# Windowed attention with sinks, gating, and two block-product matmul stages

A Trainium2 kernel in Tile, and a series of changes to it. Each change is traced through the code, then its result is given.

A front loop over `KC` builds the key and value products, after which `projections()` streams thirty groups of sixteen `mm3` steps, for the query pairs and the gates. A loop over 64 blocks (and three more to drain) interleaves those steps with `scores`, `turn` and `weigh`, while `chores` and `idle` hold small DVE and Activation items that are popped one at a time at fixed points of a block. In parallel, `sum_weights` builds sums of weight blocks in DRAM: an even step copies a block and an odd step adds a second one by an accumulating DMA. During this loop PE, SP, DVE, Activation and Pool run in the order in which the code issues them, and slots of a tag are reused once the last reader of the earlier tile has run. The later stages use the summed weights for the output projection and the gated embedding.

## The inputs

The reference program's inputs, by name, type and shape:

~~~text
x: float32 [1, 512, 2048]
p: float32 [1, 1, 512, 256]
norm_g: float32 [1, 2048]
final_g: float32 [2048]
rel_bias: float32 [32, 32]
swa_w_in: float32 [1, 2048, 4608]
swa_w_out: float32 [1, 2048, 2048]
swa_sinks: float32 [1, 32]
conv_w_in: float32 [0, 2048, 8192]
conv_kernel: float32 [0, 3, 2048]
conv_w_out: float32 [0, 2048, 2048]
ssm_w_in: float32 [0, 2048, 4096]
ssm_lam_re: float32 [0, 128, 64]
ssm_lam_im: float32 [0, 128, 64]
ssm_log_dt: float32 [0, 128]
ssm_b_re: float32 [0, 128, 64, 16]
ssm_b_im: float32 [0, 128, 64, 16]
ssm_c_re: float32 [0, 128, 16, 64]
ssm_c_im: float32 [0, 128, 16, 64]
ssm_d: float32 [0, 2048]
ssm_w_glu: float32 [0, 2048, 4096]
ssm_b_glu: float32 [0, 4096]
ssm_w_out: float32 [0, 2048, 2048]
fox_w_in: float32 [0, 2048, 8192]
fox_w_fg: float32 [0, 2048, 32]
fox_b_fg: float32 [0, 32]
fox_w_out: float32 [0, 2048, 2048]
ple_proj: float32 [1, 256, 2048]
ple_norm: float32 [1, 2048]
ple_gate: float32 [1, 2048, 2048]
~~~

## The kernel

This version passes the check below. Parts that the changes do not touch are left out, as marked.

~~~python
from contextlib import ExitStack
from functools import partial as partial_of
import numpy as np
import concourse.bass as bass
import concourse.tile as tile
from concourse import mybir
from concourse.masks import make_identity
from concourse._compat import with_exitstack
F32 = mybir.dt.float32
F32R = mybir.dt.float32r
AF = mybir.ActivationFunctionType
ALU = mybir.AluOpType
AX = mybir.AxisListType
PSUM = bass.MemoryType.PSUM
D = 2048
S = 512
P = 128
KC = D // P
NB = S // P
HEADS = 32
KVH = 4
HD = 64
PAIRS = HEADS // 2
HB = P // 2
GROUP = HEADS // KVH
QB = P // GROUP
TQ = 2 * QB
UNITS = S // TQ
KEYS = P + QB
BUCKETS = 32
MAX_DIST = 128
WINDOW = 128
PLE = 256
EPS = 1e-6
MASKED = -3.0e38
TOEP = 384
WARM = 24
XW = S + 1 + 768
def bucket_of(dist):
    exact = BUCKETS // 2
    d = np.maximum(dist, 1).astype(np.float32)
    large = exact + (
        np.log(d / exact) / np.log(MAX_DIST / exact) * (BUCKETS - exact)
    ).astype(np.int32)
    large = np.minimum(large, BUCKETS - 1)
    return np.where(dist < exact, dist, large).astype(np.int32)
@with_exitstack
def trunk_kernel(ctx: ExitStack, tc: tile.TileContext, a: dict):
    nc = tc.nc
    def pool(name, bufs=1, **kw):
        return ctx.enter_context(tc.tile_pool(name=name, bufs=bufs, **kw))
    ctx.enter_context(tc.manual_schedule(engines={mybir.EngineType.PE, mybir.EngineType.SP}))
    const = pool("const")
    psum = pool("psum", bufs=2, space=PSUM)
    banks_s = ExitStack()
    others = {"s": banks_s.enter_context(tc.tile_pool(name="psum_s", bufs=2, space=PSUM))}
    pn = const.tile([P, KC], F32, name="pn")
    whole = pool("whole", bufs=4)
    wpool = pool("wpool", bufs=3)
    acts = pool("acts", bufs=KC // 2)
    mid = ExitStack()
    more = mid.enter_context(tc.tile_pool(name="more", bufs=KC // 2))
    def quarter(name):
        return whole.tile([P, 4, S], F32, tag="quarter", name=name)
    def bank(name, tag):
        return others.get(tag, psum).tile([P, 512], F32, tag=tag, name=name)
    WE = 1024
    class Weights:
        def __init__(self, ahead):
            self.srcs, self.ahead, self.raw, self.made = [], ahead, [], []
            self.todo, self.asked, self.apart = [], 0, False
        def add(self, src):
            self.srcs.append(src)
        def load(self, upto):
            for i in range(len(self.raw), upto):
                self.raw.append(wpool.tile([P, WE], F32, tag="wraw", name=f"wraw{i}"))
                nc.sync.dma_start(self.raw[i], self.srcs[i])
        def _make(self, i):
            self.load(min(i + 2, len(self.srcs)))
            raw = self.raw[i]
            hi = wpool.tile([P, WE], F32R, tag="whi", name=f"whi{i}")
            lo = wpool.tile([P, WE], F32R, tag="wlo", name=f"wlo{i}")
            nc.scalar.copy(hi, raw)
            nc.vector.tensor_sub(lo, raw, hi.bitcast(F32))
            self.made.append(tuple(t.rearrange("p (k c) -> p k c", k=8) for t in (hi, lo)))
        def get(self, i):
            while self.asked <= min(i + self.ahead, len(self.srcs) - 1):
                self.todo.append(partial_of(self._make, self.asked))
                self.asked += 1
            while self.todo and not (self.apart and i < len(self.made)):
                self.todo.pop(0)()
            return self.made[i]
    W = Weights(ahead=2)
    def mm3(ps, sh, sl, mh, ml, first, last, more=False):
        nc.tensor.matmul(ps, sh, mh, start=first, stop=False, skip_group_check=more)
        nc.tensor.matmul(ps, sh, ml, start=False, stop=False, skip_group_check=more)
        nc.tensor.matmul(ps, sl, mh, start=False, stop=last, skip_group_check=more)
    sinkb = const.tile([P, KVH], F32, name="sinkb")
    ident = const.tile([P, P], F32, name="ident")
    make_identity(nc, ident)
    warm = const.tile([P, 1], F32, tag="one", name="warm")
    nc.vector.memset(warm, 1.0)
    nc.scalar.activation(warm, warm, AF.Sqrt)
    ones = nc.const_aps.tensor(1.0, [P, P], mybir.dt.bfloat16)
    warm_ps = bank("warm_ps", "o")
    for _ in range(WARM):
        nc.tensor.matmul(warm_ps[:, :P], ones, ones, start=True, stop=True)
    xh, xl = [], []
    q_ps = {t: bank(f"qps{t}", "p") for t in range(2)}
    blank = quarter("blank")[:, 0, : P // 2]
    nc.vector.memset(blank, 0.0)
    zeros = blank.bitcast(mybir.dt.bfloat16)
    row_of_ones = nc.const_aps.tensor(1.0, [P, S], mybir.dt.bfloat16)
    for t in range(2):
        nc.tensor.matmul(q_ps[t], zeros, row_of_ones, start=True, stop=False, skip_group_check=True)
    kt_ps = [bank(f"ktps{t}", "s") for t in range(2)]
    v_ps = [bank(f"vps{t}", "ttoo"[t]) for t in range(NB)]
    rstd1 = const.tile([P, NB], F32, name="rstd1")
    ssq1 = const.tile([P, NB], F32, tag="sums", name="ssq1")
    def run(gen):
        for _ in gen:
            pass
    def rsqrt_mean(out, ssq, n, nm):
        w = out.shape[-1]
        of = nm if w == 1 else "r"
        ms, rt, y, t = (
            const.tile([P, 1 if w == 1 else NB], F32, tag=f"{v}_{of}", name=f"{v}_{nm}")[:, :w]
# ... lines 128 to 139 left out
    kinds = [(kind, next(number[kind])) for kind in order]
    assert len(kinds) == 2 * PAIRS - 2
    for kind, c in kinds:
        for n in range(2):
            W.add(a["w_gate_in" if kind == "g" else "w_q"][c][:, n * WE : (n + 1) * WE])
    kvq = mid.enter_context(tc.tile_pool(name="kvq", bufs=1))
    rb = kvq.tile([P, S], F32, name="rb")
    pre = ExitStack()
    start_pool = pre.enter_context(tc.tile_pool(name="start", bufs=3))
    front = ExitStack()
    for k in range(KC):
        if k == 0:
            front.enter_context(
                tc.manual_schedule(engines={getattr(mybir.EngineType, v) for v in ("PE", "SP", "DVE", "Activation")})
            )
        if k == 2:
            front.close()
        both = start_pool.tile([P, 2 * 768], F32R, tag="w0s", name=f"w0s{k}")
        high_at, low_at = {512: 0, 0: 256, 256: 512}, {256: 768, 0: 1024, 512: 1280}
        def part_of(at, c, n=256):
            return both[:, at[c] : at[c] + n]
        def two_of(at):
            return both[:, min(at[0], at[256]) : max(at[0], at[256]) + 256].rearrange("p (n c) -> p n c", n=2)
        half = S // 2
        xw = start_pool.tile([P, XW], F32, tag="xw", name=f"xw{k}")
# ... lines 165 to 171 left out
        h = room.tile([P, S], F32R, tag="ah", name=f"xh{k}")
        l = room.tile([P, S], F32R, tag="al", name=f"xl{k}")
        h2, l2 = (v.rearrange("p (n c) -> p n c", n=2) for v in (h, l))
        def high(n=slice(0, 2)):
            nc.scalar.mul(h2[:, n], xr[:, n], g1)
        def low(n=slice(0, 2)):
            nc.vector.scalar_tensor_tensor(
                out=l2[:, n], in0=xr[:, n], scalar=g1, in1=h2[:, n].bitcast(F32), op0=ALU.mult, op1=ALU.subtract
            )
        def weights(c, n, cast):
            src = xw[:, w_at[c] : w_at[c] + n]
            to, rest = part_of(high_at, c, n), part_of(low_at, c) if n == 256 else two_of(low_at)[:, ::-1]
            cast(to, src)
            if n > 256:
                src, to = src.rearrange("p (n c) -> p n c", n=2), two_of(high_at)
            nc.vector.tensor_sub(rest, src, to.bitcast(F32))
# ... lines 188 to 226 left out
        for part in "hl" if f else "lh":
            for t in range(NB):
                c = slice(t * P, (t + 1) * P)
                if part == "h":
                    nc.tensor.matmul(v_ps[t], h[:, c], part_of(high_at, 256, 512), start=f, stop=e, skip_group_check=True)
                else:
                    nc.tensor.matmul(
                        v_ps[t][:, :256], l[:, c], part_of(high_at, 256), start=False, stop=False, skip_group_check=True
                    )
# ... lines 236 to 245 left out
        if k == 10:
            for h in range(GROUP):
                nc.sync.dma_start(sinkb[QB * h : QB * h + QB], a["sinks"][h].partition_broadcast(QB))
            nc.sync.dma_start(pn, a["ple_norm"])
    W.load(3)
    W.get(0)
    Q = {}
    def evac_q(c, ps, to=None):
        to = ps if to is None else to
        kv, u = divmod(c, 4)
        if u == 0:
            if kv % 2:
                tiles = [kvq.tile([P, 4 * S * 2], F32R, tag="q", name=f"q{kv}")]
            else:
                tiles = [quarter(f"q{kv}_{n}").rearrange("p k t -> p (k t)").bitcast(F32R) for n in range(2)]
            Q[kv] = [v.rearrange("p (s h q) -> p s h q", h=GROUP, q=QB) for v in tiles]
        halves = slice(0, 64), slice(64, 128)
        def scaled():
            nc.vector.scalar_tensor_tensor(out=to, in0=ps, scalar=HD ** -0.5, in1=rb, op0=ALU.mult, op1=ALU.mult)
        def split(low):
            n = S // len(Q[kv])
            for e in range(2):
                for part, of in enumerate(Q[kv]):
                    src = to[halves[e], part * n : (part + 1) * n].rearrange("p (s q) -> p s q", q=QB)
                    hi, lo = of[halves[e], :, 2 * u + e], of[halves[1 - e], :, 2 * u + e]
                    if low:
                        nc.vector.tensor_sub(lo, src, hi.bitcast(F32))
                    else:
                        nc.scalar.copy(hi, src)
        return scaled, partial_of(split, False), partial_of(split, True)
    during = ExitStack()
    during.enter_context(
        tc.manual_schedule(
            engines={getattr(mybir.EngineType, v) for v in ("PE", "SP", "DVE", "Activation", "Pool")}
# ... lines 280 to 285 left out
    kt = [kvq.tile([P, S], F32, name=f"kt{t}") for t in range(2)]
    K = {}
    def make_key(h):
        t, e = divmod(h, 2)
        k = K[h] = kvq.tile([P, S // QB, 2, QB], F32R, tag="k", name=f"k{h}", bufs=2)
        same = slice(64 * e, 64 * e + 64)
        def part(low):
            src = kt[t][same].rearrange("p (j k) -> p j k", k=QB)
            for o in (slice(0, 64), slice(64, 128)):
                if low:
                    nc.vector.tensor_sub(k[o, :, 1], src, k[same, :, 0].bitcast(F32))
                else:
                    nc.scalar.copy(k[o, :, 0], src)
        return partial_of(part, False), partial_of(part, True)
    heads = lambda v: v.rearrange("p (h d) -> p h d", h=KVH)
    V = [kvq.tile([P, KVH, 2, HD], F32R, name=f"V{t}") for t in range(NB)]
    def split(dst, v):
        return (
            lambda: nc.scalar.copy(dst[:, :, 0, :], heads(v)),
            lambda: nc.vector.tensor_sub(dst[:, :, 1, :], heads(v), dst[:, :, 0, :].bitcast(F32)),
        )
# ... lines 307 to 322 left out
    exact = BUCKETS // 2
    bk = bucket_of(np.arange(WINDOW))
    nc.gpsimd.tensor_copy(tvec[:, P - 1 : P - 1 + exact], relb[:, :exact])
    for b in range(exact, BUCKETS):
        d = np.nonzero(bk == b)[0]
        if len(d):
            lo, n = P - 1 + int(d.min()), len(d)
            nc.gpsimd.tensor_copy(tvec[:, lo : lo + n], relb[:, b : b + 1].to_broadcast([HEADS, n]))
    tdram = tc.dram_tile([HEADS, TOEP], F32, name="tdram")
    nc.gpsimd.dma_start(tdram, tvec)
    pre.close()
    banks_s.close()
    spsum = mid.enter_context(tc.tile_pool(name="psum_w", bufs=1, space=PSUM))
    apool = mid.enter_context(tc.tile_pool(name="attn", bufs=1, reuse_waits="tile"))
    U, T, PT, gates, biases = {}, {}, {}, {}, {}
    DV = apool.tile([P, NB - 1, 2, KVH * 2 * HD], F32R, name="DV")
    apool.tile([P, 8], F32, name="pad2")
    diffs = {"all": diffs_at.rearrange("p k t -> p (k t)")}
    def make_diff(n):
        w = KVH * HD
        v = values[0] if n == 3 else diffs["all"][:, 3 * S + (n - 1) * w : 3 * S + n * w]
        lower, upper = slice(0, HB), slice(HB, P)
        nc.gpsimd.tensor_sub(v[lower], values[n][lower], values[n - 1][lower])
        nc.gpsimd.tensor_sub(v[upper], values[n - 1][upper], values[n][upper])
        dst = diffs["all"][:, (n - 1) * S : n * S].bitcast(F32R)
        diffs[n] = split(dst.rearrange("p (h l d) -> p h l d", h=KVH, l=2), v)
    def spread_diff(n):
        src = diffs["all"][:, (n - 1) * S : n * S]
        for b in range(2):
            for o in range(2):
                nc.sync.dma_start(DV[HB * o : HB * o + HB, n - 1, b].bitcast(F32), src[HB * b : HB * b + HB])
    def first_chores(i, step):
        if step == 0 and i < NB - 1:
            make_diff(i + 1)
        if step and 1 <= i < NB:
            diffs[i][step - 1]()
        if step == 2 and 1 <= i - 1 < NB:
            spread_diff(i - 1)
        if step and 1 <= i - 2 < NB:
            split(V[i - 2], values[i - 2])[step - 1]()
    def load_bias(d):
        biases[d] = apool.tile([P, KEYS], F32, tag="bias", name=f"bias{d}", bufs=2)
        for h in range(GROUP):
            src = bass.AP(
                tensor=tdram.tensor, offset=tdram.offset + (GROUP * d + h) * TOEP + P - QB, ap=[[1, QB], [1, KEYS]]
            )
            nc.sync.dma_start(biases[d][QB * h : QB * h + QB], src)
    def scores(i):
        d, g = divmod(i, UNITS)
        if g == UNITS // 2 and d + 1 < KVH:
            load_bias(d + 1)
        of_keys = K[d].rearrange("p j l k -> p (j l k)")
        s_ps = spsum.tile([P, 2, S], F32, tag="w", name=f"s{i}")
        number = [min(2 * g + u + 1, GROUP + 1) * QB for u in range(2)]
        for u in range(2):
            first, n = max(2 * g + u - GROUP, 0), number[u]
            part, at = divmod(2 * g + u, S // QB // len(Q[d]))
            st = Q[d][part][:, at].rearrange("p h q -> p (h q)")
            nc.tensor.matmul(s_ps[:, u, : 2 * n], st, of_keys[:, first * 2 * QB : (first * QB + n) * 2], start=True, stop=True)
        W = KEYS + 2
        t = apool.tile([P, 2, W], F32, tag="t", name=f"t{i}", bufs=2)
        at = t[:, 0, 0:1]
        def two(of, stride, n):
            return bass.AP(tensor=at.tensor, offset=at.offset + of, ap=[at.ap[0], [stride, 2], [1, n]])
        def by_block(out, u, n):
            of = s_ps[:, u, : 2 * n].rearrange("p (j l k) -> p l j k", l=2, k=QB)
            return out.rearrange("p (j k) -> p j k", k=QB), of[:, 0], of[:, 1]
        late = QB if g >= P // TQ else 0
        seen = [t[:, 0, 0 : P + 1], t[:, 1, 1 + late : P + 2 + late] if late else t[:, 1, 0 : P + 1]]
        pr = [t[:, u, 1 + late * u : 1 + late * u + P] for u in range(2)]
        nc.gpsimd.tensor_copy(two(0, W + W - 1 if late else W, 1), sinkb[:, d : d + 1].unsqueeze(1).to_broadcast([P, 2, 1]))
        for u, n in enumerate(number):
            if n < P:
                nc.gpsimd.memset(t[:, u, 1 + n : 1 + P], -MASKED)
        yield
        bias = biases[d][:, ::-1]
        sm = apool.tile([P, 24], F32, tag="sm", name=f"sm{i}", bufs=4)
        if not late:
            for u, n in enumerate(number):
                blocks_of, high, low = by_block(t[:, u, 1 : 1 + n], u, n)
                nc.vector.tensor_add(blocks_of, high, bias[:, KEYS - n :].rearrange("p (j k) -> p j k", k=QB))
        else:
            x = t[:, :, 1 : 1 + KEYS].rearrange("p u (j k) -> p u j k", k=QB)
            of = s_ps[:, :, : 2 * KEYS].rearrange("p u (j l k) -> p u l j k", l=2, k=QB)
            spread = bias.rearrange("p (j k) -> p j k", k=QB).unsqueeze(1).to_broadcast([P, 2, KEYS // QB, QB])
            nc.vector.tensor_add(x, of[:, :, 0], spread)
        for u, n in enumerate(number):
            blocks_of, high, low = by_block(t[:, u, 1 : 1 + n], u, n)
            nc.vector.tensor_tensor_reduce(
                out=blocks_of, in0=low, in1=blocks_of, scale=-1.0, scalar=sinkb[:, d : d + 1], op0=ALU.add, op1=ALU.min,
                accum_out=sm[:, u : u + 1],
            )
        if late:
            nc.vector.tensor_tensor(
                out=two(1, W + P, QB), in0=t[:, :, 1 : 1 + QB], in1=t[:, :, 1 + P : 1 + KEYS], op=ALU.min
            )
        yield
# ... lines 420 to 425 left out
        T[i] = apool.tile([P, 2, P], F32, tag="pr", name=f"pr{i}", bufs=2)
        for u in range(2):
            out, src, w = T[i][:, u], pr[u], sm[:, 4 + u : 5 + u]
            ahead = 2 * (g + u) % GROUP * QB if late else 0
            if ahead == P // 2:
                out = out.rearrange("p (h k) -> p h k", h=2)[:, ::-1]
                nc.scalar.mul(out, src.rearrange("p (h k) -> p h k", h=2), w)
            else:
                nc.scalar.mul(out[:, ahead:], src[:, : P - ahead], w)
                if ahead:
                    nc.scalar.mul(out[:, :ahead], src[:, P - ahead :], w)
    def turn(i):
        d, g = divmod(i, UNITS)
        pr = T.pop(i)
        pt = bank(f"pt{i}", "t")[:, :256]
        for u in range(2):
            nc.tensor.transpose(pt[:, u * P : (u + 1) * P], pr[:, u, :], ident)
        j, part = divmod(i, 2)
        if part == 0:
            own = None
            if g >= P // TQ:
                own = apool.tile([P, 2, S], F32R, tag="own", name=f"own{j}")
            PT[j] = apool.tile([P, 2, S], F32R, tag="r", name=f"r{j}"), own
        r, own = PT[j]
        rh, rl = (r[:, l].rearrange("p (h t u q) -> p t u h q", h=GROUP, t=2, u=2)[:, part] for l in range(2))
        src = pt.rearrange("p (u h q) -> p u h q", u=2, h=GROUP)
        nc.scalar.copy(rh, src)
        nc.vector.tensor_sub(rl, src, rh.bitcast(F32))
        yield
        b = j % 2
        flat = lambda v, rows: v[rows].rearrange("p l (h t q) -> p t (l h) q", h=GROUP, t=2)[:, part]
        if own is not None:
            rows = slice(0, P) if b else slice(0, HB)
            sign = -1 if b else 1
            nc.gpsimd.affine_select(
                out=flat(own, rows), in_=flat(r, rows).bitcast(F32), pattern=[[0, 2 * GROUP], [sign, TQ]],
                compare_op=ALU.is_ge, fill=0.0, base=(-HB - 1 if b else 0) + sign * part * TQ, channel_multiplier=-sign,
            )
        yield
        if own is not None:
            here, there = slice(HB, P), slice(0, HB)
            if not b:
                here, there = there, here
            nc.scalar.copy(flat(own, there)[:, :GROUP], flat(own, here)[:, GROUP:].bitcast(F32))
    def weigh(j):
        kv, m = divmod(j, S // HB)
        n, b = divmod(m, 2)
        r, own = PT.pop(j)
        if m == 0:
            U[kv] = apool.tile([P, 4, S], F32, tag="u", name=f"u{kv}", bufs=2)
        out = bank(f"o{j}", "o")
        first = V[0 if n == 0 else n - 1 + b][:, kv]
        for low in range(2):
            nc.tensor.matmul(out, first, r[:, low], start=low == 0, stop=own is None and low == 1)
        yield
        if own is not None:
            nc.tensor.matmul(
                out, DV[:, n - 1, b, kv * 2 * HD : (kv + 1) * 2 * HD], own[:, 0], start=False, stop=True
            )
        yield
        ops = out.rearrange("p (u e q) -> p u e q", u=4, e=2)
        dst = U[kv][:, :, m * HB : (m + 1) * HB]
        lower, upper = slice(0, 64), slice(64, 128)
        tmp = [apool.tile([P, 4, HB], F32, tag=f"tmp{e}", name=f"tmp{e}_{j}") for e in range(2)]
        for e, (o, x) in enumerate(((lower, upper), (upper, lower))):
            nc.scalar.copy(tmp[e][o], ops[x, :, e, :])
        for e, o in enumerate((lower, upper)):
            nc.vector.tensor_add(dst[o], ops[o, :, e, :], tmp[e][o])
        if m == S // HB - 1:
            for c in range(4 * kv, 4 * kv + 4):
                weighed.add(c)
                if c in open_gates:
                    idle.append(partial_of(gate_value, c))
    weighed, open_gates = set(), set()
    chores, idle = [], []
    def gate_value(c):
        src = gates[c // 4][:, c % 4, :]
        nc.vector.scalar_tensor_tensor(
            out=src, in0=src, scalar=0.5, in1=U[c // 4][:, c % 4], op0=ALU.mult, op1=ALU.mult
        )
    def open_gate(c, ps):
        x = gates[c // 4][:, c % 4, :]
        def opened():
            nc.vector.scalar_tensor_tensor(out=x, in0=ps, scalar=1.0, in1=x, op0=ALU.add, op1=ALU.mult)
            open_gates.add(c)
            if c in weighed:
                idle.append(partial_of(gate_value, c))
        return (
            lambda: nc.vector.tensor_mul(x, ps, rb),
            lambda: nc.scalar.activation(ps, x, AF.Tanh, scale=0.5),
            opened,
        )
    def blk(t):
        return slice(t * P, (t + 1) * P)
    rooms = []
    ORDER_OUT, ORDER_PLE = (1, 7, 6, 5, 3, 4), (2, 7, 1, 6, 5, 3, 4)
    SMALL = {
# ... lines 523 to 526 left out
    def block(nm, r, c, jj, m):
        return a[nm][2 * (c - 1) + jj, 4 * (r - 1) + m]
    SUMS = [("w_out", 7), ("w_out", 5), ("w_out", 6), ("w_out", 4), ("ple_gate", 7), ("ple_gate", 5)]
    def small_block(r, c, m):
        return block("w_out", 2, 1, c - 1, 2 * (r - 1) + m)
# ... lines 532 to 534 left out
            copies.append((t, {
                7: small_block(1, 2, m), 5: small_block(1, 1, m), 6: summed.get(("small", 7, m)),
                4: summed.get(("small", 6, m)),
            }[small]))
            adds.append((t, small_block(*{7: (2, 2), 5: (1, 2), 6: (1, 1), 4: (2, 1)}[small], m)))
        for jj in range(2):
            for m in range(4):
                t = summed[nm, p, jj, m] = tc.dram_tile([P, WE], F32, name=f"{nm}_{p}_{jj}_{m}")
                first = {7: (1, 2), 5: (1, 1)}.get(p)
                copies.append((t, block(nm, *first, jj, m) if first else summed[nm, {6: 7, 4: 6}[p], jj, m]))
                adds.append((t, block(nm, *{7: (2, 2), 5: (1, 2), 6: (1, 1), 4: (2, 1)}[p], jj, m)))
    SUM_STEPS = 2 * len(copies) + 6
    SUMS_EARLY = 16
    def sum_weights(i):
        if i % 2 == 0 and i // 2 < len(copies):
            nc.sync.dma_start(*copies[i // 2])
        elif i % 2 == 1 and 0 <= i // 2 - 3 < len(adds):
            nc.gpsimd.dma_start(*adds[i // 2 - 3], accum_op=ALU.add, max_dma_last_dim=8192)
    class Pieces:
        def __init__(self):
            self.specs, self.base, self.made, self.grown, self.due = [], {}, {}, {}, []
        def add(self, kind, srcs, key=None):
            self.specs.append((kind, srcs, key))
        def _prepare(self, i):
            kind, src, key = self.specs[i]
# ... lines 560 to 562 left out
            else:
                if kind == "seed":
                    t = self.grown[key] = rooms[0].tile([P, WE], F32, tag="grown", name=f"grown{i}", bufs=8)
                else:
                    self.raws += 1
                    if far_from <= i < far_to:
                        t = rooms[0].tile([P, WE], F32, tag="grown", name=f"braw{i}", bufs=8)
                    elif rooms and i >= far_to and self.raws % 4 == 0:
                        t = rooms[0].tile([P, WE], F32, tag="fourth", name=f"braw{i}")
                    else:
                        t = wpool.tile([P, WE], F32, tag="wraw", name=f"braw{i}")
                nc.sync.dma_start(t.rearrange("p (k c) -> p k c", k=2) if kind == "proj" else t, src)
            self.base[i] = t
        def _split(self, i):
            raw = self.base.pop(i)
            hi = wpool.tile([P, WE], F32R, tag="whi", name=f"bhi{i}")
            lo = wpool.tile([P, WE], F32R, tag="wlo", name=f"blo{i}")
            nc.scalar.copy(hi, raw)
            nc.vector.tensor_sub(lo, raw, hi.bitcast(F32))
            self.made[i] = tuple([t[:, :512], t[:, 512:]] for t in (hi, lo))
        def split_last(self, k, hi, lo):
            i = len(self.specs) - 8 + k
            raw = self.base.pop(i)
            nc.scalar.copy(hi, raw)
            nc.vector.tensor_sub(lo, raw, hi.bitcast(F32))
            self.made[i] = tuple([t[:, :512], t[:, 512:]] for t in (hi, lo))
        done = raws = 0
        def ahead(self, i):
            last = len(self.specs) - 9
            for n in range(max(i, 0), min(i + 6, last) + 1):
                kind = self.specs[n][0]
                if n not in self.base and n >= self.done and kind != "grow" and (kind == "seed" or n <= i + (6 if far_from <= n < far_to else 4 if i >= far_to else 3)):
                    self._prepare(n)
            while self.done <= min(i + 2, last):
                self._split(self.done)
                self.done += 1
        def get(self, i):
            self.ahead(i)
            key = self.specs[i][2]
            if key is not None:
                n = next((n for n in range(i + 1, len(self.specs)) if self.specs[n][2] == key), None)
                if n is not None:
                    self.due.append((i + 6, n))
            while self.due and self.due[0][0] <= i:
                self._prepare(self.due.pop(0)[1])
            return self.made.pop(i)
    B = Pieces()
    def add_stage(nm, order):
        at = {}
        def add_embeds(p, jj):
            if nm == "ple_gate" and p in (1, 5, 3, 4):
                j = jj + 2 * (p in (5, 3))
                B.add("proj", a["ple_proj"].rearrange("(k p) d -> p k d", p=P)[:, :, j * 512 : (j + 1) * 512])
        for p in order:
            for jj in range(2):
                if nm == "ple_gate" and (p, jj) == (4, 0):
                    for v in range(2):
                        at["e", v] = len(B.specs)
                        add_embeds(p, v)
                at[p, jj] = []
                for m in range(4):
                    at[p, jj].append(len(B.specs))
                    if (nm, p) in SUMS:
                        src = summed[nm, p, jj, m]
# ... lines 627 to 632 left out
                    if q is not None:
                        v = at.setdefault(("small", q), [])
                        src = summed.get(("small", q, len(v)))
                        if src is None:
                            src = small_block(*{1: (1, 1), 2: (2, 1), 3: (2, 2)}[q], len(v))
                        v.append(len(B.specs))
                        B.add("one", src)
                if p != 4:
# ... lines 641 to 645 left out
    class Forms:
        def __init__(self, quarters, nm):
            self.q, self.nm, self.made = quarters, nm, {}
        def steps(self, p):
            self.made[p] = []
            for h in range(2):
# ... lines 652 to 667 left out
                for n in range(2):
                    v = src[:, 2 * n : 2 * n + 2]
                    fh = acts.tile([P, 2, 256], F32R, tag="ah", name=f"fh{self.nm}{p}_{h}{n}")
                    fl = acts.tile([P, 2, 256], F32R, tag="al", name=f"fl{self.nm}{p}_{h}{n}")
# ... lines 672 to 680 left out
                    yield
    out_forms = Forms(gates, "o")
    first_form = out_forms.steps(1)
    def projections():
        parts = {}
        for m, (kind, c) in enumerate(kinds):
            while any(v in chores for v in parts.get(m - 2, ())):
                chores.pop(0)()
            ps = bank(f"{kind}ps{c}", "p")
            for k in range(KC):
                if m == len(kinds) - 1 and k % 8 == 0:
                    B.ahead(k // 8 - 2)
                if m == len(kinds) - 1 and 2 <= k:
                    next(first_form, None)
                wh, wl = W.get(2 * m + k // 8)
                mm3(ps, wh[:, k % 8, :], wl[:, k % 8, :], xh[k], xl[k], k == 0, k == KC - 1)
                if k == KC - 1:
                    if kind == "g" and c % 4 == 0:
                        gates[c // 4] = quarter(f"gate{c // 4}")
                    parts[m] = (evac_q if kind == "q" else open_gate)(c, ps)
                    chores.extend(parts[m])
                yield
    def some(of, n=1):
        for _ in range(min(n, len(of))):
            of.pop(0)()
    nc.scalar.mul(sinkb, sinkb, -1.0)
    proj = projections()
    load_bias(0)
    W.apart = True
    AHEAD = 5 * KC // 2
    for n in range(AHEAD):
        next(proj)
        if n % 4 == 3 and W.todo:
            W.todo.pop(0)()
        if n >= 2 * KC or n >= KC and n % 2:
            some(chores)
        if n >= 6 and n % 4 == 2 and n // 4 <= SUMS_EARLY // 2:
            sum_weights(2 * (n // 4 - 1))
    blocks = KVH * UNITS
    def sums_in(i):
        if i == 0:
            return ()
        if i < 4:
            return range(4 * i + 3, min(4 * i + 7, SUMS_EARLY), 2)
        n, of = SUM_STEPS - SUMS_EARLY, blocks - 4
        return range(SUMS_EARLY + (i - 4) * n // of, SUMS_EARLY + (i - 3) * n // of)
    left = KC * len(kinds) - AHEAD - KC // 2
    softmax = iter(())
    for i in range(blocks + 3):
        before, softmax = softmax, scores(i) if i < blocks else iter(())
        turned = turn(i - 2) if 2 <= i < blocks + 2 else iter(())
        value = weigh(i // 2 - 2) if 4 <= i and i % 2 == 0 else iter(())
        next(value, None)
        next(turned, None)
        next(softmax, None)
        next(turned, None)
        next(before, None)
        next(softmax, None)
        first_chores(i, 0)
        if i in (6, 20, 36):
            idle.extend(make_key(1 + i // 16))
        todo = left // (blocks + 2 - i) if i < blocks + 2 else 0
        left -= todo
        for n in range(max(todo, 6)):
            if n < todo:
                next(proj)
            if n == 0:
                first_chores(i, 1)
                some(W.todo)
                some(chores or idle)
            elif n == 1:
                next(value, None)
            elif n == 2:
                if len(chores) > 1:
                    some(chores)
            elif n == 3:
                next(turned, None)
                next(value, None)
                next(softmax, None)
            elif n == 4:
                first_chores(i, 2)
                some(chores or idle)
            elif n == 5:
                next(softmax, None)
        if i < blocks:
            for n in sums_in(i):
                sum_weights(n)
    for _ in proj:
        some(chores or idle)
    while chores or idle:
        some(chores or idle)
    during.close()
    mid.close()
    others["s"] = pool("psum_s2", space=PSUM, bufs=2, reuse_waits="tile")
    late = pool("late", reuse_waits="tile")
    rooms.append(late)
    x1s = late.tile([P, 4, NB, 512], F32, name="x1s")
    x1 = [x1s[:, j] for j in range(4)]
    fg = late.tile([P, D], F32, name="fg")
    pTh = late.tile([P, 2, S], F32R, name="pTh")
    pTl = late.tile([P, 2, S], F32R, name="pTl")
    ssq2 = const.tile([P, NB, 4], F32, name="ssq2")
    ssq3 = const.tile([P, NB, 5], F32, name="ssq3")
    chain = {}
    def banks(p, jj, nm):
        if p in (6, 5, 3):
            return chain[jj]
        tag = ("to" if p in (7, 2) else "sp")[jj]
        ps = [bank(f"{nm}{p}_{jj}_{tb}", tag) for tb in range(2)]
        if p == 1:
            chain[jj] = ps
        return ps
    later = []
    def some_later(parts):
        for _ in range(-(-len(later) // parts)):
            later.pop(0)()
    def unit(p, jj, at, forms, todo, between=lambda m: None):
# ... lines 798 to 800 left out
        for m in range(4):
            bh, bl = B.get(at[p, jj][m])
            for kk in range(2):
                k = 2 * m + kk
                fh, fl = f[m]
                for tb in range(2):
                    mm3(ps[tb], fh[:, kk, blk(tb)], fl[:, kk, blk(tb)], bh[kk], bl[kk], first and k == 0, k == 7, not first)
            some_later(4 - m)
            todo()
            between(m)
        return ps
    def load_x(j, queue):
        queue.dma_start(x1[j], a["x"].rearrange("(t p) d -> p t d", p=P)[:, :, j * 512 : (j + 1) * 512])
    def partial(nm):
        return late.tile([P, 2, 2, 512], F32, tag="partial", name=nm, bufs=2)
    def squares(t, j):
        junk = late.tile([P, 512], F32, tag="junk", name=f"junk{j}_{t}", bufs=3)
        nc.scalar.activation(junk, x1[j][:, t, :], AF.Square, accum_out=ssq2[:, t, j : j + 1])
    hT = {}
    def turn(kp, th, tag):
        g = kp // 2
        if g not in hT:
            hT[g] = quarter(f"hT{g}")
        tp = bank(f"tp{kp}_{th}", tag)
        for n in range(2):
            k = 2 * kp + n
            for tb in range(2):
                src = x1[k // 4][:, 2 * th + tb, (k % 4) * P : (k % 4 + 1) * P]
                nc.tensor.transpose(tp[:, (2 * n + tb) * P : (2 * n + tb + 1) * P], src, ident)
        for n in range(2):
            k = 2 * kp + n
            nc.scalar.mul(hT[g][:, k % 4, th * 256 : th * 256 + 256], tp[:, n * 256 : n * 256 + 256], pn[:, k : k + 1])
    ple_forms = Forms(hT, "g")
    ple_first = ple_forms.steps(2)
    missing = {(j, t): {(0, 0): 1, (1, 0): 3, (0, 1): 1, (1, 1): 2}[t // 2, j // 2] for j in range(4) for t in range(NB)}
    for part, n in {(0, 0): 2, (1, 0): 1, (0, 1): 3, (1, 1): 2}.items():
        missing[part] += n
    def add_to_x(j, t, sign, ps):
        xt = x1[j][:, t, :]
        if sign > 0:
            nc.vector.tensor_add(xt, ps, xt)
        else:
            nc.vector.tensor_sub(xt, xt, ps)
        missing[j, t] -= 1
        if not missing[j, t]:
            squares(t, j)
    halves = [gates[2 + h][:, :, :256].rearrange("p k (r t) -> p r k t", r=2) for h in range(2)]
    sums_at = late.tile([P, 2 * WE], F32, tag="spare", name="small_sums")
    sigma, tau = (sums_at[:, n * 512 : (n + 1) * 512].rearrange("p (k t) -> p k t", k=4) for n in range(2))
    small_forms = {}
    def small_form(q):
# ... lines 852 to 856 left out
        fh, fl = (
            acts.tile([P, 2, 256], F32R, tag=tag, name=f"small_{tag}{q}").rearrange("p k (h t) -> p (k h) t", h=2)
# ... lines 859 to 898 left out
    def add_y(p, jj, tb, ps):
        c11, c12, c21, c22 = ((2 * v + jj, 2 * u + tb) for u in range(2) for v in range(2))
        whither = {
            1: [(c11, -1)], 7: [(c22, 1), (c21, -1)], 6: [(c21, -1)], 5: [(c22, 1)], 3: [(c12, 1)],
            4: [(c21, 1)],
        }[p]
        for (j, t), sign in whither:
            add_to_x(j, t, sign, ps)
# ... lines 907 to 917 left out
            def between(m):
                q = small_steps.get((p, jj, m))
                if q is not None:
                    next(small_made.setdefault(q, small_form(q)))
                q = SMALL.get((p, jj), {}).get(m)
                if q is not None:
                    small(q)
            def todo():
                step = next(calls)
                part = x_at.get((p, jj, step))
                if part is not None:
                    load_x(part, nc.sync)
                next(nxt, None)
                if p == 4:
                    for _ in range({0: 1, 1: 2, 2: 2, 3: 2, 5: 1, 6: 2, 7: 2}.get(4 * jj + step, 0)):
                        turn(*turns.pop(0), "o")
                    if jj:
                        next(ple_first, None)
# ... lines 936 to 948 left out
    rstd2 = const.tile([P, NB], F32, name="rstd2")
    ss2 = const.tile([P, NB], F32, tag="sums", name="ss2")
    pT = wpool.tile([P, WE], F32, tag="wraw", name="pT").rearrange("p (k t) -> p k t", k=2)
# ... lines 952 to 955 left out
    def embed(t, w, tag, c=slice(0, 512)):
        e_ps = bank(f"e{t}_{done[t]}", tag)
        for k in range(2):
            mm3(e_ps[:, c], pTh[:, k, blk(t)], pTl[:, k, blk(t)], w[0][k][:, c], w[1][k][:, c], k == 0, k == 1)
        return e_ps
# ... lines 961 to 978 left out
    def gain(j):
        return fg[:, j * 512 : (j + 1) * 512]
    def by_gain(t, j):
        nc.vector.tensor_mul(x1[j][:, t, :], x1[j][:, t, :], gain(j))
    def store(t, j):
        nc.sync.dma_start(a["out"][t * P : (t + 1) * P, j * 512 : (j + 1) * 512], x1[j][:, t, :])
    def row(t, j, yn):
        xt = x1[j][:, t, :]
        nc.vector.scalar_tensor_tensor(out=xt, in0=xt, scalar=yn, in1=gain(j), op0=ALU.mult, op1=ALU.mult)
    s2, s7 = partial("s2"), partial("s7")
    turns = [(kp, 1) for kp in range(4)]
    def gate(p, jj, ps, e):
        zs = []
        for tb in range(2):
# ... lines 993 to 1005 left out
            else:
                zs.append((tb, 2 + jj, ps[tb], late.tile([P, 512], F32, tag="junk", name=f"z{jj}_{tb}", bufs=3)))
        return [gated(*z, e[z[0]]) for z in zs]
    def gate_later(*v):
        zs = gate(*v)
        steps = [[partial_of(next, z, None) for z in zs] for _ in range(3)]
        if v[0] == 5:
            moved.append(steps.pop())
        later[:0] = [step for of in steps for step in of]
    moved = []
    spare = late.tile([P, 2 * WE], F32R, tag="spare", name="spare")
    rooms4 = {}
    early = {(5, 0, 3): 0, (5, 1, 1): 1, (5, 1, 3): 2, (3, 0, 1): 3, (3, 0, 3): 4, (3, 1, 1): 5, (3, 1, 3): 6}
    def split_last(k):
        if k == 0:
            B.split_last(k, spare[:, :WE], spare[:, WE:])
            return
        if k % 2:
            rooms4[(k - 1) // 2] = quarter(f"last{k}").rearrange("p k t -> p (k t)").bitcast(F32R)
        lo = late.tile([P, WE], F32R, tag="grown", name=f"low{k}", bufs=8)
        B.split_last(k, rooms4[(k - 1) // 2][:, (k - 1) % 2 * WE : ((k - 1) % 2 + 1) * WE], lo)
# ... lines 1027 to 1064 left out
    def block(jj, tb, tag, e_tag, c=slice(0, 512)):
        ps = bank(f"last{jj}_{tb}_{c.start}", tag)
        for k in range(8):
            fh, fl = f[k // 2]
            bh, bl = B.made[at_ple[4, jj][k // 2]]
            mm3(ps[:, c], fh[:, k % 2, blk(tb)], fl[:, k % 2, blk(tb)], bh[k % 2][:, c], bl[k % 2][:, c], k == 0, k == 7)
        e_ps = embed(2 + tb, w[jj], e_tag, c)
        z = s2[:, jj, tb, c]
        def opened():
            nc.vector.tensor_sub(z, ps[:, c], z)
            return gated(2 + tb, jj, z, z, e_ps, c)
        return opened
# ... lines 1077 to 1084 left out
    yn2 = const.tile([P, 3], F32, name="yn2")
    ssum = const.tile([P, 3], F32, name="ssum")
# ... lines 1087 to 1124 left out
    base, ms, rt, ys, nw, yn = (const.tile([P, 1], F32, name=f"{v}_3") for v in ("base", "ms", "rt", "ys", "nw", "yn"))
    im = const.tile([P, 1], F32, tag="one", name="im_3")
# ... lines 1127 to 1148 left out
    def scaled(x):
        nc.vector.tensor_scalar(x, x, ys, nw, op0=ALU.mult, op1=ALU.mult)
    xs = [x1[j][:, 3, :] for j in range(4)]
    def scaled_by_gain(x, c):
        nc.vector.scalar_tensor_tensor(out=x, in0=x, scalar=yn, in1=gain(1)[:, c], op0=ALU.mult, op1=ALU.mult)
# ... lines 1154 to 1195 left out
def kernel(**inputs):
# ... lines 1197 to 1200 left out
    for name, v in laid_out(inputs).items():
        arrays[f"in_{name}"] = v
        aps[name] = nc.dram_tensor(f"in_{name}", v.shape, mybir.dt.from_np(v.dtype), kind="ExternalInput").ap()
    aps["out"] = nc.dram_tensor("out_0", (S, D), F32, kind="ExternalOutput").ap()
# ... lines 1205 to 1209 left out
~~~

## The check

Each version is built for the chip and then run in the instruction-level simulator with its race detector on. The run must end, and the outputs must be finite and agree with the reference within bounds. A version can fail by a data race (a PSUM bank conflict among them), a semaphore race, a deadlock, NaN or inf, wrong values, a read of memory that it has not written, or a refusal by the build. The simulator fills memory that was never written with NaN and refuses most reads of bytes that still belong to an earlier tile. Tile gives a tile its slot at its first write; tiles of one tag take their slots in the order in which the code first writes them, while other ready work may be reordered; a deadlock over slots is found when the kernel is built.

## Change 1, to the kernel above

This one passes the check and is taken as given; some later changes start from it.

~~~diff
--- before.py
+++ after.py
@@ -544,7 +544,7 @@
                 copies.append((t, block(nm, *first, jj, m) if first else summed[nm, {6: 7, 4: 6}[p], jj, m]))
                 adds.append((t, block(nm, *{7: (2, 2), 5: (1, 2), 6: (1, 1), 4: (2, 1)}[p], jj, m)))
     SUM_STEPS = 2 * len(copies) + 6
-    SUMS_EARLY = 16
+    SUMS_EARLY = 20
     def sum_weights(i):
         if i % 2 == 0 and i // 2 < len(copies):
             nc.sync.dma_start(*copies[i // 2])
@@ -714,14 +714,14 @@
             W.todo.pop(0)()
         if n >= 2 * KC or n >= KC and n % 2:
             some(chores)
-        if n >= 6 and n % 4 == 2 and n // 4 <= SUMS_EARLY // 2:
-            sum_weights(2 * (n // 4 - 1))
+        if n % 4 == 2 and n // 4 < SUMS_EARLY // 2:
+            sum_weights(2 * (n // 4))
     blocks = KVH * UNITS
     def sums_in(i):
         if i == 0:
             return ()
         if i < 4:
-            return range(4 * i + 3, min(4 * i + 7, SUMS_EARLY), 2)
+            return range(4 * i + 3, 4 * i + 7 if i < 3 else SUMS_EARLY, 2)
         n, of = SUM_STEPS - SUMS_EARLY, blocks - 4
         return range(SUMS_EARLY + (i - 4) * n // of, SUMS_EARLY + (i - 3) * n // of)
     left = KC * len(kinds) - AHEAD - KC // 2
@@ -747,15 +747,16 @@
             if n == 0:
                 first_chores(i, 1)
                 some(W.todo)
-                some(chores or idle)
+                if i % 2 or i >= blocks:
+                    some(chores or idle)
             elif n == 1:
                 next(value, None)
             elif n == 2:
-                if len(chores) > 1:
-                    some(chores)
+                next(value, None)
+                if i % 2:
+                    some(chores or idle)
             elif n == 3:
                 next(turned, None)
-                next(value, None)
                 next(softmax, None)
             elif n == 4:
                 first_chores(i, 2)
~~~

## Change 2, to the kernel above

~~~diff
--- before.py
+++ after.py
@@ -714,14 +714,14 @@
             W.todo.pop(0)()
         if n >= 2 * KC or n >= KC and n % 2:
             some(chores)
-        if n >= 6 and n % 4 == 2 and n // 4 <= SUMS_EARLY // 2:
-            sum_weights(2 * (n // 4 - 1))
+        if n % 4 == 2 and n // 4 < SUMS_EARLY // 2:
+            sum_weights(2 * (n // 4))
     blocks = KVH * UNITS
     def sums_in(i):
         if i == 0:
             return ()
         if i < 4:
-            return range(4 * i + 3, min(4 * i + 7, SUMS_EARLY), 2)
+            return range(4 * i + 3, 4 * i + 7 if i < 3 else SUMS_EARLY, 2)
         n, of = SUM_STEPS - SUMS_EARLY, blocks - 4
         return range(SUMS_EARLY + (i - 4) * n // of, SUMS_EARLY + (i - 3) * n // of)
     left = KC * len(kinds) - AHEAD - KC // 2
~~~

The change starts the early `sum_weights` copies four projection steps sooner and rewrites the bound of `sums_in` for `i` equal to 3, with `SUMS_EARLY` still 16. Two things are to be checked: whether the even steps 0 to 14 and odd steps 7 to 15 are each issued once, and whether no early copy reads a `summed` tile whose add is issued later.

`SUMS_EARLY // 2` is 8, so `n % 4 == 2 and n // 4 < SUMS_EARLY // 2` holds for `n` 2, 6, up to 30, and `sum_weights(2 * (n // 4))` receives 0, 2, up to 14. `sums_in` gives 7 and 9 in block 1, 11 and 13 in block 2, and `range(15, 16, 2)`, which is 15, in block 3. Steps 1, 3 and 5 would give add indices -3 to -1 and issue nothing. Block 4 starts at 16 and each later range starts where the last ended. Each step is issued once.

The early copies are `copies[0]` to `copies[7]`. Every entry of `SUMS` appends at least eight pairs, so all of them belong to `("w_out", 7)`. Its sources are `small_block(1, 2, m)` and `block(nm, *first, jj, m)` with `first` equal to `(1, 2)`, slices of a weight input. None reads a `summed` tile, so starting four steps sooner overtakes no add. The add of index j has step 2j + 7 and is issued in block 1 or later, after its own copy at step 2j, and both write the same tile, which orders them.

Verdict: it passes the check.

Result: the version passed the check.

## Change 3, on top of change 1

~~~diff
--- before.py
+++ after.py
@@ -747,8 +747,7 @@
             if n == 0:
                 first_chores(i, 1)
                 some(W.todo)
-                if i % 2 or i >= blocks:
-                    some(chores or idle)
+                some(chores or idle)
             elif n == 1:
                 next(value, None)
             elif n == 2:
~~~

The change makes the chore call at `n == 0` unconditional again, so even blocks also take one chore or idle item there. Two things are to be checked: whether each first write to a `quarter` or `q` slot is issued after the last read of the tile it replaces, and whether both halves of `make_key` precede the first `scores` that reads that `K[d]`.

Three items join `chores` when a group ends. A gate first writes its `quarter` in the first item; a query pair writes its tile in the second, `nc.scalar.copy(hi, src)`. Q[0], Q[1] and Q[2] are last read by `scores(15)`, `scores(31)` and `scores(47)`, each at the top of its block. Groups 7, 13 and 20 end at `n` 3 of blocks 14, 30 and 46, behind the added call; their second items come at `n` 0 of blocks 15, 31 and 47, after those reads. Up to group 20, the first writes that change block are second items of groups 3, 6, 9, 12 and 18, moving to blocks 4, 12, 20, 28 and 42. None passes the top of block 15, 31 or 47, so no first write overtakes a last read.

Key halves enter `idle` at blocks 6, 20 and 36. K[1] goes out at block 6 `n` 0 and block 7 `n` 4. Blocks 21 to 24 leave six free calls for K[2] behind at most four gate values. Blocks 36 to 43 leave eleven for K[3] behind at most eight. `scores(16)`, `scores(32)` and `scores(48)` come later.

Verdict: it passes the check.

Result: the version passed the check.

## Change 4, on top of change 1

~~~diff
--- before.py
+++ after.py
@@ -760,7 +760,8 @@
                 next(softmax, None)
             elif n == 4:
                 first_chores(i, 2)
-                some(chores or idle)
+                if i % 2 or len(chores) > 1 or i >= blocks:
+                    some(chores or idle)
             elif n == 5:
                 next(softmax, None)
         if i < blocks:
~~~

The change makes the chore call at `n == 4` conditional: an even block below `blocks` takes an item only when `chores` holds more than one. Two things are to be checked: whether each `gate_value` reading `U[kv]` is issued before `weigh` first writes the `u` tile that reuses its slot, and whether both halves of `make_key` are issued before `scores` reads that `K[d]`.

`weigh(24)` runs in block 52 and its tail, at `n` 2, makes the first write of `U[3]`. Tag `u` has two slots, held by `U[1]` and `U[2]`, so every `gate_value` of `c` 4 to 7 must be issued earlier. `scores(48)` reads Q[3] at the top of block 48, and group 21 ends in that block at `n` 5. Hence groups 0 to 20 hold all fourteen query groups and seven gates, and gate 7 is group 21. Its three chores run in block 49, and `opened`, at `n` 4, queues `gate_value(7)`. Block 50 is even with `chores` empty, so no call is made. In block 51 the step at `n` 0 ends group 22, and its three chores take all three calls.

In block 52 the DVE `tensor_add` into `U[3]` waits for the slot of `U[1]`; that slot waits for `gate_value(7)`; and `gate_value(7)` stands behind the add on DVE, which runs in issue order. `U[2]` needs gate values 8 to 11, later still. The circle is closed.

`make_key` is not at fault: K[1] goes out in blocks 7 and 9, and K[2] and K[3] each find seven free calls in odd blocks.

Verdict: it deadlocks.

Result: the version deadlocked.

~~~text
DeadlockException: Deadlock detected!
Tile t54_4189 (needed by I-4190, InstTensorCopy from kernel.py::393) is waiting for a slot of tag 't' of pool 'attn' (bufs=2); all of that tag's slots are held by t52_4074, t53_4130.
Tile u3_4061 (needed by I-4103, InstTensorTensor from kernel.py::493) is waiting for a slot of tag 'u' of pool 'attn' (bufs=2); all of that tag's slots are held by u1_2143, u2_3088.
Tile wraw52_4263 (needed by I-4264, InstDMACopy from kernel.py::77) is waiting for a slot of tag 'wraw' of pool 'wpool' (bufs=3); all of that tag's slots are held by wraw49_4087, wraw50_4144, wraw51_4204.
If the tiles on a line above must be live at the same time, raise bufs= for their tag or give some of them another tag.
  line 1207, in kernel: with tile.TileContext(nc) as tc, tc.manual_schedule(engines={mybir.EngineType.PE}):
~~~

## Change 5, on top of change 1

~~~diff
--- before.py
+++ after.py
@@ -752,11 +752,11 @@
             elif n == 1:
                 next(value, None)
             elif n == 2:
-                next(value, None)
-                if i % 2:
-                    some(chores or idle)
+                if len(chores) > 1:
+                    some(chores)
             elif n == 3:
                 next(turned, None)
+                next(value, None)
                 next(softmax, None)
             elif n == 4:
                 first_chores(i, 2)
~~~

The change moves the last step of `weigh` back to `n == 3` and lets `n == 2` take a chore whenever `chores` holds more than one, in every block. Two things are to be checked: whether both halves of `make_key` are issued before `scores` reads that `K[d]`, and whether each `gate_value` reading `U[kv]` precedes the first write of the `u` tile reusing its slot.

`make_key` enters `idle` at blocks 6, 20 and 36; `idle` is served at `n` 0 of odd blocks and `n` 4 of all, when `chores` is empty. K[1] goes out at block 8 `n` 4 and block 9 `n` 0. For K[2] the free calls lie in blocks 21, 24, 25, 27 (two) and 29: six, against two halves and at most gate values 0 to 3. For K[3], blocks 36 to 45 leave seven, against two halves and at most gate values 4 and 5, since ten of the sixteen groups ended by then are query groups. All halves precede their `scores`.

`U[2]` is first written in block 36 at `n` 3, in the slot of `U[0]`. The version it starts from has its last free call before that in block 34, so gate 3 is group 14 or earlier; here group 14's chores still run in block 33, and block 34's call is free. `U[3]` is first written in block 52. Group 21 ends after `scores(48)`, so groups 0 to 20 hold all fourteen query groups and gate 7 is group 21. Its chores run in block 49, and `gate_value(7)` runs at `n` 4 of block 50.

Verdict: it passes the check.

Result: the version passed the check.

## Change 6, on top of change 5

~~~diff
--- before.py
+++ after.py
@@ -721,7 +721,7 @@
         if i == 0:
             return ()
         if i < 4:
-            return range(4 * i + 3, 4 * i + 7 if i < 3 else SUMS_EARLY, 2)
+            return range(4 * i + 3, min(4 * i + 7, SUMS_EARLY), 2)
         n, of = SUM_STEPS - SUMS_EARLY, blocks - 4
         return range(SUMS_EARLY + (i - 4) * n // of, SUMS_EARLY + (i - 3) * n // of)
     left = KC * len(kinds) - AHEAD - KC // 2
~~~

The change restores `min(4 * i + 7, SUMS_EARLY)` as the bound in `sums_in` for blocks 1 to 3, with `SUMS_EARLY` at 20. Two things are to be checked: whether every odd step from 7 up to `SUMS_EARLY` reaches `sum_weights`, and whether each `summed` tile has received both its copy and its add before a later copy or `B` reads it.

`AHEAD` is 40, so the early loop issues even steps 0 to 18 at `n` 2 to 38. `sums_in(1)` gives 7 and 9, and `sums_in(2)` gives 11 and 13. For block 3 the bound is `min(19, 20)`, so `range(15, 19, 2)` gives 15 and 17. Block 4 starts at `SUMS_EARLY`, which is 20. Step 19 belongs to no range and is never issued. In `sum_weights` it stands for index `19 // 2 - 3`, so `adds[6]` is lost.

`copies[6]` is issued at step 12, so its tile is written. Each entry of `SUMS` appends at least eight pairs, so index 6 belongs to `("w_out", 7)`, whose tiles should hold block `(1, 2)` plus block `(2, 2)`. This one holds block `(1, 2)` alone. The copy for `("w_out", 6)` takes that tile as its source, and the one for `("w_out", 4)` takes the result, so the gap passes into three sums that `B` reads as weights. No wait is missing, since an add that is never issued leaves nothing to wait for. All numbers are finite, and the products built on these sums are wrong.

Verdict: it gives wrong values.

Result: the version gave wrong values.

~~~text
output 0 (1, 512, 2048): relative error 2.500e-01 (under 2e-2 is asked for); farthest at (0, 176, 2016): 71.53883361816406 for -23.22654151916504
~~~

## Change 7, to the kernel above

~~~diff
--- before.py
+++ after.py
@@ -544,7 +544,7 @@
                 copies.append((t, block(nm, *first, jj, m) if first else summed[nm, {6: 7, 4: 6}[p], jj, m]))
                 adds.append((t, block(nm, *{7: (2, 2), 5: (1, 2), 6: (1, 1), 4: (2, 1)}[p], jj, m)))
     SUM_STEPS = 2 * len(copies) + 6
-    SUMS_EARLY = 16
+    SUMS_EARLY = 20
     def sum_weights(i):
         if i % 2 == 0 and i // 2 < len(copies):
             nc.sync.dma_start(*copies[i // 2])
~~~

The change raises `SUMS_EARLY` from 16 to 20 and leaves the early loop and `sums_in` as written. Two things are to be checked: whether the early loop, within its `AHEAD` iterations, issues every even step of `sum_weights` below `SUMS_EARLY`, and whether blocks 1 to 3 issue every odd step from 7 up to `SUMS_EARLY`.

`range(AHEAD)` ends at `n` 39. The line `if n >= 6 and n % 4 == 2 and n // 4 <= SUMS_EARLY // 2` therefore holds for `n` 6 to 38, and `sum_weights(2 * (n // 4 - 1))` receives 0, 2, up to 16. Step 18 would need `n` 42. Block 4 starts at 20, so step 18, `copies[9]`, is issued nowhere.

Blocks 1 to 3 issue 7, 9; 11, 13; and `range(15, 19, 2)`, which is 15 and 17. Step 19, `adds[6]`, is missing too.

`small_block` indexes `2 * (r - 1) + m`, so `("w_out", 7)` puts two small tiles before its eight, and `copies[9]` is its `jj` 1, `m` 3 tile, `w_out_7_1_3`. Its add has step 25 and is issued after block 3 with `accum_op=ALU.add`. The Trainium skill's DMA page states that an accumulate reads its destination. That memory was never written and holds NaN, so the add leaves the whole tile NaN. The missing `adds[6]` leaves finite wrong weights that only the output comparison would show, so the NaN is met first.

Verdict: it produces NaN or inf.

Result: the version produced NaN or inf.

~~~text
NonfiniteError: w_out_7_1_3_791 has 131072 nan elements, 100%
~~~
